# A change to a kernel

A Trainium2 kernel in raw Bass. Each change is traced through the code before it is run; then its result is given, and at the end why.

## The inputs

From the reference program:

~~~python
D_MODEL = 1024
BATCH = 1
SEQ = 256
DEPTH = 2
N_A_LAYERS = DEPTH // 2
N_B_LAYERS = DEPTH - N_A_LAYERS
Q_BLOCK = 128
NEG_INF = -1e30
NORM_EPS = 1e-6
NSA_HEADS = 16
NSA_GROUPS = 4
NSA_HPG = NSA_HEADS // NSA_GROUPS
NSA_DH = 64
CMP_BLOCK = 32
CMP_STRIDE = 16
CMP_HIDDEN = 256
SLC_BLOCK = 64
SLC_TOP = 16
WINDOW = 512
FORCE_SCORE = 1e4
NSA_IN_WIDTH = NSA_HEADS * NSA_DH + 6 * NSA_GROUPS * NSA_DH + 3 * NSA_HEADS
MLA_HEADS = 8
QK_NOPE = 128
QK_ROPE = 64
MLA_V = 128
Q_LORA = 384
KV_LORA = 256
ROPE_THETA = 10000.0
FFN_HIDDEN = -(-8 * D_MODEL // (3 * 256)) * 256
_gather_bg = jax.vmap(jax.vmap(lambda src, idx: src[idx]))
N_MIXERS = 2
D_FF = 2816
CONV_WIDTH = 31
N_HEADS = 8
HEAD_DIM = 64
QK_WIDTH = N_HEADS * 2 * HEAD_DIM
V_WIDTH = N_HEADS * 2 * HEAD_DIM
RMS_EPS = 1e-6
SUBLN_EPS = 1e-5
LN_EPS = 1e-5
N_CONV_LAYERS = (DEPTH + 1) // 2
N_ATTN_LAYERS = DEPTH // 2
_drawn_inputs = setup_inputs
def setup_inputs(seed=0):
    out = dict(first_inputs(seed))
    for name, value in second_inputs(seed + 1).items():
        if name != "x":
            out[name + "_2"] = value
    return out
def setup_inputs(seed=0):
    import zlib
    import numpy as np
    out = dict(_drawn_inputs(seed))
    spreads = {}
    factors = {'a_attn_norm': 3.271,
     'a_q_norm': 7.081,
     'a_kcmp_norm': 8.0,
     'a_kslc_norm': 8.0,
     'a_kwin_norm': 8.0,
     'a_cmp_pos_k': 8.0,
     'a_cmp_pos_v': 4.598,
     'a_cmp_k_b1': 8.0,
     'a_cmp_v_b1': 8.0,
     'kv_norm': 7.716,
     'kv_c_norm': 7.987,
     'kv_k_norm': 8.0,
     'b_attn_norm': 8.0,
     'b_q_a_norm': 8.0,
     'b_q_norm': 8.0,
     'conv_b_pw1_2': 21.299,
     'conv_ln_b_2': 22.686,
     'attn_lambda_q1_2': 30.94,
     'attn_subln_g_2': 21.968,
     'ffn_norm_pre_2': 6.706,
     'ffn_norm_post_2': 8.0,
     'mix_norm_pre_2': 4.996,
     'mix_norm_post_2': 6.871,
     'conv_b_dw_2': 8.0,
     'conv_ln_g_2': 8.0,
     'conv_b_pw2_2': 8.0,
     'attn_lambda_q2_2': 8.0,
     'attn_lambda_k2_2': 8.0}
    for name, (base, spread) in spreads.items():
        noise = np.random.default_rng([zlib.crc32(name.encode()), seed]).standard_normal(out[name].shape)
        drawn = base * np.exp(spread * noise) if base else spread * noise
        out[name] = jnp.asarray(drawn.astype(out[name].dtype))
    for name, factor in factors.items():
        out[name] = (out[name] * factor).astype(out[name].dtype)
    return out
~~~

## The kernel

This version passes the check below. Parts that the changes do not touch are left out, as marked.

~~~python
from contextlib import ExitStack
import numpy as np
import concourse.bass as bass
from concourse import mybir
ALU = mybir.AluOpType
ACT = mybir.ActivationFunctionType
F32 = mybir.dt.float32
F32R = mybir.dt.float32r
AX = mybir.AxisListType.X
P = 128
T = 256
NT = T // P
D = 1024
DC = D // P
EPS = 1e-6
LN_EPS = 1e-5
# ... lines 17 to 37 left out
AHEAD = 5
BEHIND = 3
H3 = 8
# ... lines 41 to 46 stand in the diff
U_QKV, U_WO, U_F6, U_END = 141, 149, 152, 174
UNITS = U_END + 2
COLS = [("attn_norm", 8), ("kv_norm", 8), ("b_attn_norm", 8), ("ffn_norm", 16), ("ffn_pre", 32),
# ... lines 50 to 57 left out
NCOLS = _at
# ... lines 59 to 61 left out
for _n, _w in (("ident", 128), ("ones", 128), ("causal", 512), ("mask", 512), ("dist", 512),
# ... lines 63 to 94 left out
        before = max([last.get(b, -1) for row in banks for b in row])
# ... lines 96 to 143 left out
def build(nc, stream, cols_d, rows_d, wide_d, taps_d, x_d, const_d, out_d):
    ctx = ExitStack()
    with ctx:
        def sb(name, shape, dt=F32):
            return ctx.enter_context(nc.sbuf_tensor(name, shape, dt))
        def sem(name):
            return ctx.enter_context(nc.semaphore(name))
        raw = sb("raw", [P, 2, UNIT])
        whi = sb("whi", [P, 2, UNIT], F32R)
        wlo = sb("wlo", [P, 2, UNIT], F32R)
        x = sb("x", [P, NT, D])
        xn = sb("xn", [P, NT, D])
        hthi = sb("hthi", [P, DC, T], F32R)
        htlo = sb("htlo", [P, DC, T], F32R)
# ... lines 158 to 160 left out
        hidhi = sb("hidhi", [P, 2, T], F32R)
        hidlo = sb("hidlo", [P, 2, T], F32R)
        wide = sb("wide", [P, 2, D])
        cols = sb("cols", [P, NCOLS])
# ... lines 165 to 176 left out
        lam = sb("lam", [P, 8])
# ... lines 178 to 180 left out
        bank = [ctx.enter_context(nc.psum_tensor(f"bank{i}", [P, 512], F32)) for i in range(8)]
        acc, tp, gub = bank[0:4], bank[4:6], bank[6:8]
        spare_banks = {RD[name] + 2 + j: (gub if name in INTO_GUB else acc)[j] for name in INTO_GUB + INTO_ACC for j in range(2)}
        def round_bank(r):
            return spare_banks.get(r, tp[r % 2])
        ident = const[:, KO["ident"]:KO["ident"] + P]
        ones = const[:, KO["ones"]:KO["ones"] + P]
        def col(name, i=0):
            return cols[:, CO[name] + i:CO[name] + i + 1]
# ... lines 190 to 196 left out
        conv_c = proj[:, 2304:4352].rearrange("p (c n) -> p c n", c=8)
        conv_s = proj[:, 4352:6400].rearrange("p (c n) -> p c n", c=8)
        conv_r = proj[:, 6400:6912].rearrange("p (c n) -> p c n", c=2)
        tap_w = {c: (tr[:, 2048 + 1024 * (c - BY_DVE):3072 + 1024 * (c - BY_DVE)] if c < 7 else att[:, 0:1024])
                 .rearrange("p (g q n) -> p g q n", g=STACK, q=SHIFTS) for c in range(BY_DVE, 8)}
        stacked = [v.rearrange("p (g n) -> p g n", g=STACK) for v in (
# ... lines 203 to 209 stand in the diff
        sq1 = att[:, 0:NT * 24 * 64].rearrange("p (t n) -> p t n", t=NT)
        blk = tr[:, 6144:6144 + 1920]
        kd = tr[:, 6144:8192].rearrange("p (t g d n) -> p t g d n", t=NT, g=8, d=2)
# ... lines 213 to 221 left out
        blkhi = hthi[:, :, :].rearrange("p c n -> p (c n)")[:, 0:1920]
        blklo = htlo[:, :, :].rearrange("p c n -> p (c n)")[:, 0:1920]
# ... lines 224 to 234 left out
        junk = [proj[:, 2304 + i * PITCH:2304 + (i + 1) * PITCH] for i in range(6)]
# ... lines 236 to 238 left out
        gate_up_bank = [b[:, :].rearrange("p (h n) -> p h n", h=2) for b in gub]
        s_sc = att[:, 0:1024].rearrange("p (i b n) -> p i b n", i=2, b=2)
        s_pr = att[:, 1024:2048].rearrange("p (i b n) -> p i b n", i=2, b=2)
# ... lines 242 to 247 stand in the diff
        s_hia, s_hib = sem("hi_a_done"), sem("hi_b_done")
        s_loa, s_lob = sem("lo_a_done"), sem("lo_b_done")
        s_usea, s_useb = sem("piece_a_used"), sem("piece_b_used")
        s_act, s_dve = sem("act_own"), sem("dve_own")
        s_x = sem("x_updated")
        s_std, s_rs = sem("std_done"), sem("rstd_done")
        s_gu, s_cgu = sem("gate_up_scaled"), sem("pw1_scaled")
        s_fin = sem("ffn_bank_finished")
        s_tr = sem("transposed")
        s_tf = [sem("transpose_bank_taken_0"), sem("transpose_bank_taken_1")]
        s_thi = sem("operand_hi_done")
        s_eva, s_evd = sem("step_taken_by_act"), sem("step_taken_by_dve")
        s_silu, s_hf, s_hh, s_hid = sem("silu_done"), sem("hidden_full"), sem("hidden_hi"), sem("hidden_done")
        s_fg = sem("gained_output_ready")
        s_half = sem("first_tile_done")
        s_sco, s_bia, s_exp, s_prob = sem("scores_done"), sem("scores_biased"), sem("exp_done"), sem("probs_done")
        s_pv = sem("values_summed")
        s_oh, s_ol, s_od = sem("output_hi_done"), sem("output_lo_done"), sem("output_taken")
        s_pss, s_phs = sem("post_square_summed"), sem("post_halves_added")
        s_pw, s_sig, s_glu = sem("pw1_gate_done"), sem("sigmoid_done"), sem("glu_done")
        s_out = sem("stored")
        s_tap, s_gtd = sem("tap_weights_loaded"), sem("gated_stored")
        s_stk = [sem(f"stacked_{i}") for i in range(SLOTS)]
        s_dw, s_cc = sem("chunk_convolved"), sem("chunk_biased")
        ev = {name: sem(name) for name in (
            "blk_ready", "sq1_ready", "ss1_ready", "qn_ready", "kd_ready",
            "hx_ready", "vz_ready", "gelu_in", "gelu_sig", "gelu_ready", "w2_done", "kcd_ready",
# ... lines 275 to 281 stand in the diff
        def pw1_ready(eng, u, m, c):
            if m == 0:
                eng.wait_ge(s_pw, sum(1 for w in PW1 for mm, q in enumerate(w) if mm == 0 and q % 2 and q <= 2 * c + 1))
            elif m == 1:
                eng.wait_ge(s_usea, u + 1)
            else:
                eng.wait_ge(s_useb, u + 1)
# ... lines 289 to 297 stand in the diff
            sp.dma_start(const[:, P:], const_d[:, P:NKEEP]).then_inc(s_ldk, 16)
            sp.dma_start(rows[:, :], rows_d[0].partition_broadcast(P)).then_inc(s_ldr, 16)
            sp.dma_start(biasc, const_d[:, NKEEP:NCONST]).then_inc(s_ldbc, 16)
            with sp.Fori(1, UNITS // 2) as i:
                for j in range(2):
                    sp.wait_ge(s_loa, i * 2 + (j - 1))
                    sp.dma_start(raw[:, j, 0:UA], stream[i * 2 + j, :, 0:UA]).then_inc(s_lda[j], 16)
                    sp.wait_ge(s_lob, i * 2 + (j - 1))
                    sp.dma_start(raw[:, j, UA:UNIT], stream[i * 2 + j, :, UA:UNIT]).then_inc(s_ldb[j], 16)
            for j in range(2):
                sp.wait_ge(s_lda[j], 16 * (UNITS // 2))
                sp.wait_ge(s_ldb[j], 16 * (UNITS // 2))
            for j in range(2):
                sp.wait_ge(s_x, 4 * UPDATES - 2 + 2 * j)
                sl = slice(j * 512, (j + 1) * 512)
                sp.dma_start(out_d.rearrange("(t p) n -> p t n", p=P)[:, :, sl], x[:, :, sl]).then_inc(s_out, 16)
            sp.wait_ge(s_out, 32)
        @block.gpsimd
        def _(pool):
# ... lines 317 to 322 left out
            for n in range(7):
                if n == 0:
                    pool.wait_ge(ev["cm1"], 1)
                if n == 2:
                    pool.wait_ge(s_ol, 16)
                    pool.wait_ge(s_x, 12)
# ... lines 329 to 354 left out
        def _(act):
            n = dict(own=0, thi=0)
            def own(ins):
                n["own"] += 1
                ins.then_inc(s_act, 1)
                act.wait_ge(s_act, n["own"])
            def hi_a(u, i=0):
                s = u % 2
                act.wait_ge(s_lda[s], i * 16 + 16 * (u // 2 + 1))
                if u >= 2:
                    act.wait_ge(s_usea, i * 2 + (u - 1))
                nc.scalar.activation(whi[:, s, 0:UA], raw[:, s, 0:UA], ACT.Copy).then_inc(s_hia, 1)
            def hi_b(u, i=0):
                s = u % 2
                act.wait_ge(s_ldb[s], i * 16 + 16 * (u // 2 + 1))
                if u >= 2:
                    act.wait_ge(s_useb, i * 2 + (u - 1))
                nc.scalar.activation(whi[:, s, UA:UNIT], raw[:, s, UA:UNIT], ACT.Copy).then_inc(s_hib, 1)
# ... lines 373 to 387 left out
            def evict(u, dst, m):
# ... lines 389 to 391 left out
                for j, (c, w) in enumerate(STEPS[u][2]):
                    ins = nc.scalar.activation(dst(0, u, c, w), acc[banks[0][j]][:, 0:w], ACT.Copy, scale=rs[:, NORM:NORM + 1])
                ins.then_inc(s_eva, 1)
            def sqrt_table():
                nc.scalar.activation(lam[:, 6:7], ident[:, 0:1], ACT.Sqrt)
            def sqrt(name, cnt, dim, eps, at=0):
# ... lines 398 to 400 left out
                nc.scalar.activation(std[0:r, at:at + cnt], ss[0:r, at:at + cnt], ACT.Sqrt,
                                     scale=1.0 / dim, bias=eps).then_inc(s_std, 1)
# ... lines 403 to 421 stand in the diff
                                                   scale=1.0 if gain is None else gain)
                    ins.then_inc(s_thi, 1)
            def ffn(fi, m):
                f = FUNITS[fi]
# ... lines 426 to 431 stand in the diff
                    act.wait_ge(s_gu, i * 2 + (FC * fi + j + 1))
                    nc.scalar.activation(sg[:, j, :], gu[:, j, 0:T], ACT.Silu).then_inc(s_silu, 1)
# ... lines 434 to 467 left out
            def attention(kind, besides={}):
                base, cnt = ITEM0[kind], NITEM[kind]
                def post(i):
                    g = base + i
                    if kind == "nsa" and i % 4 == 3:
                        act.wait_ge(s_pv, g + 1)
                        nc.scalar.activation(hthi[:, i // 4, :], gub[(i // 4) % 2][:, 0:T], ACT.Copy).then_inc(s_oh, 1)
                    if kind == "mla":
                        act.wait_ge(s_pv, g + 1)
                        nc.scalar.activation(hthi[:, i, :], gub[i % 2][:, 0:T], ACT.Copy).then_inc(s_oh, 1)
# ... lines 478 to 488 left out
                for i in range(cnt + LAG):
# ... lines 490 to 492 left out
                    if i < cnt:
                        act.wait_ge(s_bia, g + 1)
                        act.wait_ge(s_tr, item_round(kind, i - 2) + 1 if i >= 2 else RD[kind])
                        for b in range(2):
                            nk = {"nsa": P * (i % 2 + 1), "mla": P * (b + 1), "diff": T}[kind]
                            ins = nc.scalar.activation(s_pr[:, g % 2, b, 0:nk], s_sc[:, g % 2, b, 0:nk], ACT.Exp,
                                                       scale=1.0 if kind == "nsa" else -1.0,
                                                       bias=nmax[:, g % 2, b:b + 1],
                                                       accum_out=lsum[:, g % 2, b:b + 1])
                        ins.then_inc(s_exp, 1)
                    if 1 <= i <= cnt:
# ... lines 504 to 506 left out
                        if g >= 2:
                            act.wait_ge(s_pv, g - 1)
# ... lines 509 to 518 stand in the diff
                    r = RD["kcvc"] + 1
                    act.wait_ge(s_tr, r + 1)
                    for b in range(2):
                        src = tp[r % 2][64 * b:64 * b + 64, :].rearrange("p (a n) -> p a n", a=2)
                        nc.scalar.activation(kc2[0:64, 1, :, b, :], src, ACT.Copy)
                        ins = nc.scalar.activation(kc2[64:128, 1, :, b, 0:T - 1], src[:, :, 1:T], ACT.Copy)
                    ins.then_inc(s_tf[r % 2], 1)
            hi_b(U_CMP)
            hi_a(U_CMP + 1)
            act.wait_ge(s_evd, plan[U_IN + 6][3])
            act.wait_ge(s_eva, plan[U_IN + 6][2])
# ... lines 530 to 546 left out
            for q in range(4):
                ins = nc.scalar.activation(att[:, q * GJ:(q + 1) * GJ], tp[r % 2][:, q * GJ:(q + 1) * GJ], ACT.Identity,
                                           bias=col("b1", q))
# ... lines 550 to 605 left out
            operand("op_bq", [(c, col("b_attn_norm", c)) for c in range(DC)], U_KVA + 1,
                    after_first=lambda: evict(U_KVA, lambda t, u, c, w: kva[:, t, c:c + w], 2))
# ... lines 608 to 664 left out
            for r in range(4):
                rr = RD["k2"] + r
                act.wait_ge(s_tr, rr + 1)
                nc.scalar.activation(kT2[:, 2 * r:2 * r + 2, :], tp[rr % 2][:, :].rearrange("p (a n) -> p a n", a=2),
                                     ACT.Copy, scale=col("knope")).then_inc(s_tf[rr % 2], 1)
            for r in range(2):
                rr = RD["kpe"] + r
                act.wait_ge(s_tr, rr + 1)
                nc.scalar.activation(kpT[:, 2 * r:2 * r + 2, :], tp[rr % 2][:, :].rearrange("p (a n) -> p a n", a=2),
                                     ACT.Copy).then_inc(s_tf[rr % 2], 1)
# ... lines 675 to 690 left out
            def biased(c):
                act.wait_ge(s_dw, c - BY_DVE + 1)
                nc.scalar.activation(conv_c[:, c, :], conv_bank[c], ACT.Identity, bias=col("b_dw", c)).then_inc(s_cc, 1)
            for w, chunks in enumerate(PW1):
                u = U_PW1 + w
                if w > 0:
                    hi_b(u)
                hi_a(u + 1)
                if w == 0:
                    norm(5)
                for q in chunks:
                    if q % 2:
                        c = q // 2
                        act.wait_ge(s_cgu, c + 1)
                        nc.scalar.activation(sg[:, c % 2, :], gu[:, c % 2, T:2 * T], ACT.Sigmoid,
                                             bias=col("b_pw1", 8 + c)).then_inc(s_sig, 1)
# ... lines 707 to 709 left out
                biased(c)
            for q in range(4):
                act.wait_ge(ev["centred"], q + 1)
# ... lines 713 to 720 stand in the diff
                for c in (2 * q, 2 * q + 1):
                    ins = nc.scalar.activation(conv_s[:, c, :], conv_c[:, c, :], ACT.Silu, scale=col("ln_g", c),
                                               bias=col("ln_b", c))
                own(ins)
                h = slice(2 * q, 2 * q + 2)
                nc.scalar.activation(hthi[:, h, :], conv_s[:, h, :], ACT.Copy).then_inc(ev["conv_hi"], 1)
            mixer_out(U_PW2)
            post_mixer(1)
            hi_b(U_F4)
            operand("op_f4", [(c, col("ffn_pre", 8 + c)) for c in range(DC)], U_F4)
            ffn(3, 6)
# ... lines 732 to 738 stand in the diff
            operand("op_qkv", [(c, col("mix_pre", 8 + c)) for c in range(DC)], U_QKV)
            def k3_copies(first):
                act.wait_ge(ev["kz_zeroed"], 2)
                for r in (first, first + 1):
                    rr = RD["k3"] + r
                    act.wait_ge(s_tr, rr + 1)
                    for m in range(2):
                        ins = nc.scalar.activation(
                            kz[m * 64:(m + 1) * 64, m, 2 * r:2 * r + 2, :],
                            tp[rr % 2][m * 64:(m + 1) * 64, :].rearrange("p (a n) -> p a n", a=2), ACT.Copy)
                    ins.then_inc(s_tf[rr % 2], 1)
            for u in range(U_QKV, U_QKV + 8):
                step(u, lambda t, u, c, w: p3[:, t, (u - U_QKV) * PITCH + c:(u - U_QKV) * PITCH + c + w], 8, u == U_QKV)
                if u == U_QKV + 1:
                    act.wait_ge(ev["lam_sum"], 1)
                    nc.scalar.activation(lam[:, 2:4], lam[:, 0:2], ACT.Exp).then_inc(ev["lam_exp"], 1)
# ... lines 755 to 767 left out
        def _(pe):
# ... lines 769 to 775 left out
            def busy(cnt, of=hthi, out=gub[1]):
                for _ in range(cnt):
                    nc.tensor.matmul(out[:, 0:T], of[:, 0, 0:P], of[:, 1, :], start=True, stop=True)
# ... lines 779 to 788 left out
            def operand(name, src, nchunks):
                rounds(name, (nchunks + 1) // 2, P,
                       lambda q: [(P, P, src(t, 2 * q + j)) for j in range(min(2, nchunks - 2 * q)) for t in range(NT)])
# ... lines 792 to 806 left out
            def operand_in_two(name, src, there, spare=(0, 0)):
# ... lines 808 to 820 left out
                busy(spare[0], hidhi)
                one(0)
                one(1)
                busy(spare[1], hidhi)
                return hi_ready, all_turned, lo_ready
            def x_operand_in_two(name, m):
                def there(q):
# ... lines 828 to 834 stand in the diff
                def there(q):
# ... lines 836 to 842 stand in the diff
                r = RD[name]
                pe.wait_ge(s_rs, RSTD[f"n{m}"] + 1)
                bank_free(r)
                for t in range(NT):
                    ins = nc.tensor.matmul(tp[r % 2][:, t * P:(t + 1) * P],
                                           rs[:, NORM + t:NORM + t + 1].to_broadcast([P, P]), ident, start=True, stop=True)
# ... lines 849 to 853 left out
            def step(u, k0=0, ready=None):
# ... lines 855 to 860 left out
                pe.wait_ge(s_loa, u + 1)
                used_a = b_ready = False
                for k in range(kk):
# ... lines 864 to 868 left out
                    for t in range(NT):
                        for j, (c, w) in enumerate(pieces):
                            sl = slice(k * pitch + c, k * pitch + c + w)
                            lhs = slice(t * P, (t + 1) * P)
                            ins = mm3(acc[banks[t][j]][:, 0:w], hthi[:, k0 + k, lhs], htlo[:, k0 + k, lhs],
                                      whi[:, s, sl], wlo[:, s, sl], k == 0, k == kk - 1)
                    if (k + 1) * pitch >= UA and not used_a:
# ... lines 876 to 878 left out
            def step_in_two(u, ready):
                hi_ready, all_turned, lo_ready = ready
                kk, pitch, pieces = STEPS[u]
                s, w = u % 2, pieces[-1][1]
                banks, before, _, _ = plan[u]
# ... lines 884 to 893 stand in the diff
                    for t in range(NT):
                        sl, lhs = slice(k * pitch, k * pitch + w), slice(t * P, (t + 1) * P)
                        nc.tensor.matmul(acc[banks[t][0]][:, 0:w], hthi[:, k, lhs], whi[:, s, sl], start=k == 0, stop=False)
                        nc.tensor.matmul(acc[banks[t][0]][:, 0:w], hthi[:, k, lhs], wlo[:, s, sl], start=False, stop=False)
                    if k == 1:
                        all_turned()
                for k in range(kk):
                    lo_ready(k)
                    for t in range(NT):
                        sl, lhs = slice(k * pitch, k * pitch + w), slice(t * P, (t + 1) * P)
                        ins = nc.tensor.matmul(acc[banks[t][0]][:, 0:w], htlo[:, k, lhs], whi[:, s, sl], start=False,
                                               stop=k == kk - 1)
                    if (k + 1) * pitch >= UA and k * pitch < UA:
                        ins.then_inc(s_usea, 1)
                ins.then_inc(s_useb, 1)
            def step_by_tile(u, hi, lo, k0):
# ... lines 910 to 912 left out
                pe.wait_ge(s_loa, u + 1)
# ... lines 914 to 929 left out
            def gate_up_first(f, ready):
                hi_ready, all_turned, lo_ready = ready
                s = f % 2
                pe.wait_ge(s_loa, f + 1)
                for k in range(DC):
                    hi_ready(k)
                    for half in range(2):
                        out, at = gub[0][:, half * T:(half + 1) * T], half * 1024 + k * P
                        nc.tensor.matmul(out, whi[:, s, at:at + P], hthi[:, k, :], start=k == half == 0, stop=False,
                                         skip_group_check=True)
                        nc.tensor.matmul(out, wlo[:, s, at:at + P], hthi[:, k, :], start=False, stop=False,
                                         skip_group_check=True)
                    if k == 1:
                        all_turned()
                for k in range(DC):
                    lo_ready(k)
                    for half in range(2):
                        out, at = gub[0][:, half * T:(half + 1) * T], half * 1024 + k * P
                        ins = nc.tensor.matmul(out, whi[:, s, at:at + P], htlo[:, k, :], start=False, stop=k == DC - 1,
                                               skip_group_check=True)
                ins.then_inc(s_usea, 1)
            def gate_up(f, c, i=0, halfway=None):
                s, b = (f + c) % 2, c % 2
                pe.wait_ge(s_loa, i * 2 + (f + c + 1))
# ... lines 954 to 961 left out
            def down(f, fi, c, i=0, start=False, stop=False):
# ... lines 963 to 965 left out
                for j in range(2):
                    for t in range(NT):
                        lhs, sl = slice(t * P, (t + 1) * P), slice(UA + j * 512, UA + (j + 1) * 512)
                        nc.tensor.matmul(acc[2 * t + j][:, :], hidhi[:, b, lhs], whi[:, s, sl], start=start, stop=False,
                                         skip_group_check=True)
                        nc.tensor.matmul(acc[2 * t + j][:, :], hidhi[:, b, lhs], wlo[:, s, sl], start=False, stop=False,
                                         skip_group_check=True)
# ... lines 973 to 988 left out
            def down_prev(f, fi, i):
# ... lines 990 to 992 left out
                for t in range(NT):
                    for j in range(2):
                        lhs, sl = slice(t * P, (t + 1) * P), slice(UA + j * 512, UA + (j + 1) * 512)
                        for a, w in ((hidhi, whi), (hidhi, wlo), (hidlo, whi)):
                            ins = nc.tensor.matmul(acc[2 * t + j][:, :], a[:, 1, lhs], w[:, s, sl], start=False, stop=False,
                                                   skip_group_check=True)
# ... lines 999 to 1079 left out
            pe.wait_ge(s_ldi, 16)
# ... lines 1081 to 1083 left out
            pe.wait_ge(s_eva, plan[U_IN + 3][2])
            pe.wait_ge(s_evd, plan[U_IN + 3][3])
# ... lines 1086 to 1091 left out
            for w in range(3):
                u = U_CMP + w
                s = u % 2
                for m in range(12 if w < 2 else 8):
                    e = 12 * w + m
                    v = e // 16
                    if m == 0:
                        pe.wait_ge(s_loa, u + 1)
# ... lines 1100 to 1215 left out
            for w, chunks in enumerate(PW1):
                u = U_PW1 + w
                s = u % 2
                pe.wait_ge(s_loa, u + 1)
# ... lines 1220 to 1249 left out
            mean_of(range(4, 6))
            convolve(7)
            mean_of(range(6, 8)).then_inc(ev["mean_done"], 1)
# ... lines 1253 to 1261 stand in the diff
            ffn(3, 6)
            ffn(4, 7)
            step_in_two(U_QKV, x_operand_in_two("op_qkv", 8))
# ... lines 1265 to 1276 left out
            busy(24, hidhi, acc[3])
# ... lines 1278 to 1283 left out
        def _(dve):
            n = dict(own=0)
            V = nc.vector
            def own(ins):
                n["own"] += 1
                ins.then_inc(s_dve, 1)
                dve.wait_ge(s_dve, n["own"])
            def lo_a(u, i=0):
                s = u % 2
                dve.wait_ge(s_hia, i * 2 + (u + 1))
                V.tensor_tensor(wlo[:, s, 0:UA], raw[:, s, 0:UA], whi[:, s, 0:UA].bitcast(F32), ALU.subtract)\
                    .then_inc(s_loa, 1)
# ... lines 1296 to 1322 left out
            def add_steps(first):
                for u in range(first, first + 3):
                    step(u)
                    a, w = (u - first) * PITCH, STEPS[u][2][0][1]
                    for t in range(NT):
                        ins = V.tensor_tensor(x[:, t, a:a + w], x[:, t, a:a + w], acc[plan[u][0][t][0]][:, 0:w], ALU.add)
                        if u == first + 2:
                            ins.then_inc(s_x, 2)
                    if u < first + 2:
                        ins.then_inc(s_evd, 1)
            def rstd(name, cnt, r=P, at=0):
                dve.wait_ge(s_std, RSTD[name] + 1)
                V.reciprocal(rs[0:r, at:at + cnt], std[0:r, at:at + cnt]).then_inc(s_rs, 1)
# ... lines 1336 to 1338 left out
                copied_rows(name)
            def copied_rows(name):
                r = RD[name]
# ... lines 1342 to 1352 stand in the diff
                                                     scalar=gain, in1=hi[:, dst, :].bitcast(F32),
                                                     op0=ALU.mult, op1=ALU.subtract)
                    ins.then_inc(s_tf[r % 2], 1)
            both = rb[:, :].unsqueeze(1).to_broadcast([P, 2, T])
            def ffn(fi, m):
                f = FUNITS[fi]
                def chunk(j, i=0, first=False):
                    lo_a(f + j + 1, i)
# ... lines 1361 to 1372 left out
                    V.tensor_copy(hidhi[:, j, :], hidf[:, j, :]).then_inc(s_hh, 1)
# ... lines 1374 to 1381 left out
            def add_ffn(f):
                for j in range(2):
                    for t in range(NT):
# ... lines 1385 to 1389 left out
                        V.tensor_tensor(x[:, t, sl], x[:, t, sl], acc[2 * t + j][:, :], ALU.add).then_inc(s_x, 1)
            def post_ffn(k, row):
# ... lines 1392 to 1411 left out
                for j in range(2):
                    for t in range(NT):
                        add_scaled(t, slice(j * 512, (j + 1) * 512)).then_inc(s_x, 1)
# ... lines 1415 to 1417 left out
            def add_first_half(k):
                for q in range(2):
# ... lines 1420 to 1422 left out
                    ins.then_inc(s_x, 1)
            def add_second_half(k):
                dve.wait_ge(s_fg, POST_BASE[k] + POST_PIECES[k])
                for t in range(NT):
                    add_scaled(t, slice(512, 1024)).then_inc(s_x, 1)
# ... lines 1428 to 1456 left out
            def attention(kind, besides={}):
                base, cnt = ITEM0[kind], NITEM[kind]
                def bias(i):
# ... lines 1460 to 1508 left out
                def post(i):
                    if kind == "nsa" and i % 4 == 3:
                        c = i // 4
                        dve.wait_ge(s_oh, c + 1)
                        V.tensor_tensor(htlo[:, c, :], gub[c % 2][:, 0:T], hthi[:, c, :].bitcast(F32), ALU.subtract)\
                            .then_inc(s_ol, 1)
                    if kind == "mla":
                        dve.wait_ge(s_oh, 8 + i + 1)
                        V.tensor_tensor(htlo[:, i, :], gub[i % 2][:, 0:T], hthi[:, i, :].bitcast(F32), ALU.subtract)\
                            .then_inc(s_ol, 1)
                for i in range(cnt + LAG):
                    if i < cnt:
                        bias(i)
                    if 1 <= i <= cnt:
                        probs(i - 1)
                    if i in besides:
# ... lines 1525 to 1533 stand in the diff
                    for half in range(2):
                        src = kc2[:, v, :, :, :].rearrange("p a b n -> p (a b) n").rearrange("p g (j c r) -> p g j c r", c=8, r=2)
                        src = src[:, :, half:half + NCMP, :, 0].rearrange("p g j c -> p c g j")
                        at = (v * 16 + half * 8) * GJ
                        pos = cols[:, CO["pos"] + v * 16 + half * 8:CO["pos"] + v * 16 + half * 8 + 8]
                        ins = V.tensor_tensor(blk[:, at:at + 8 * GJ].rearrange("p (c g j) -> p c g j", c=8, g=G1), src,
                                              pos.unsqueeze(2).unsqueeze(3).to_broadcast([P, 8, G1, NCMP]), ALU.add)
                own(ins)
            for u in range(U_IN, U_IN + 7):
                step(u, lambda t, u, c, w: p1[:, t, (u - U_IN) * PITCH + c:(u - U_IN) * PITCH + c + w], 0, u == U_IN,
                     blocks if u == U_IN + 5 else None)
                if u == U_IN + 4:
                    r = RD["kcvc"]
                    dve.wait_ge(s_tr, r + 1)
                    for b in range(2):
                        src = tp[r % 2][64 * b:64 * b + 64, :].rearrange("p (a n) -> p a n", a=2)
# ... lines 1550 to 1553 left out
            for v in range(2):
                h = slice(v * 16 * GJ, (v + 1) * 16 * GJ)
                own(V.tensor_copy(blkhi[:, h], blk[:, h]))
                V.tensor_tensor(blklo[:, h], blk[:, h], blkhi[:, h].bitcast(F32), ALU.subtract).then_inc(ev["blk_ready"], 1)
# ... lines 1558 to 1585 left out
            for r in range(4):
                rr = RD["q1"] + r
                dve.wait_ge(s_tr, rr + 1)
                V.tensor_scalar(qT[:, 2 * r:2 * r + 2, :], tp[rr % 2][:, :].rearrange("p (a n) -> p a n", a=2),
                                col("q_norm"), DH ** -0.5, ALU.mult, ALU.mult).then_inc(s_tf[rr % 2], 1)
# ... lines 1591 to 1713 left out
            for r in range(4):
                rr = RD["q2"] + r
                dve.wait_ge(s_tr, rr + 1)
                V.tensor_scalar(qT[:, 2 * r:2 * r + 2, :], tp[rr % 2][:, :].rearrange("p (a n) -> p a n", a=2),
                                col("qnope"), None, ALU.mult).then_inc(s_tf[rr % 2], 1)
# ... lines 1719 to 1749 left out
            for w, chunks in enumerate(PW1):
# ... lines 1751 to 1755 left out
                for m, q in enumerate(chunks):
                    if q % 2:
# ... lines 1758 to 1762 left out
                        V.scalar_tensor_tensor(out=conv_u[:, c, PAD:PAD + T], in0=gu[:, c % 2, 0:T], scalar=col("b_pw1", c),
# ... lines 1764 to 1769 left out
            dve.wait_ge(ev["mean_done"], 1)
            mean = mean_bank.unsqueeze(1).to_broadcast([P, 2, T])
            for q in range(4):
# ... lines 1773 to 1784 stand in the diff
                    dve.wait_ge(ev["conv_hi"], q)
                    V.tensor_tensor(htlo[:, h, :], conv_s[:, h, :], hthi[:, h, :].bitcast(F32), ALU.subtract)\
                        .then_inc(ev["conv_lo"], 1)
            dve.wait_ge(s_ldw[1], 16)
            mixer_out(U_PW2, 1, 2, lambda sl: wide[:, 1, sl])
            operand("op_f4", [(c, col("ffn_pre", 8 + c)) for c in range(DC)])
            ffn(3, 6)
            post_ffn(2, 3)
            operand("op_f5", [(c, col("ffn_pre", 16 + c)) for c in range(DC)])
# ... lines 1794 to 1796 left out
            operand("op_qkv", [(c, col("mix_pre", 8 + c)) for c in range(DC)])
            lv = rows[:, RO["lambda"]:RO["lambda"] + 256].rearrange("p (a b n) -> p a b n", a=2, b=2)
            own(V.tensor_tensor(lamt[:, :].rearrange("p (a n) -> p a n", a=2), lv[:, :, 0, :], lv[:, :, 1, :], ALU.mult))
            V.tensor_reduce(lam[:, 0:2], lamt[:, :].rearrange("p (a n) -> p a n", a=2), AX, ALU.add).then_inc(ev["lam_sum"], 1)
# ... lines 1801 to 1830 left out
def chunks(w, pitch=None):
# ... lines 1832 to 1948 left out
~~~

## The check

Each version is built for the chip and then run in the instruction-level simulator with its race detector on. The run must end, and the outputs must be finite and agree with the reference within bounds. A version can fail by a data race, a semaphore race, a deadlock, NaN or inf, wrong values, a read of memory that it has not written, or a refusal by the build. The simulator fills memory that was never written with NaN and refuses most reads of bytes that still belong to an earlier tile. The race detector takes semaphore waits and drains, with what follows from them, as order. Queue order serves between TensorE's matmuls and transposes, except in the row-tile case below; on another engine it does not order a compute instruction's write after an earlier compute instruction's read, whatever the distance. It also counts as data races, when nothing orders them, two engines on one PSUM bank and 32-partition quadrant, reads included; two matmuls from different row tiles of one tiling mode into one bank and quadrant; and two Pool instructions in which different Q7 cores both read or both write the same 16 partitions, the cores being counted from each operand's start partition. A wait on an engine's compute instruction covers its earlier compute instructions. Most reads of SBUF or PSUM bytes last written under another tensor's name are refused, padding included.

## Change 1, to the kernel above

~~~diff
--- before.py
+++ after.py
@@ -41,6 +41,7 @@
 LAMBDA_INIT = 0.8 - 0.6 * float(np.exp(-0.3))
 UNIT, UA = 3072, 2048
 PITCH = UNIT // DC
+U0 = 2 * PITCH
 U_IN, U_CMP, U_OUT, U_F1 = 0, 7, 10, 13
 U_KVA, U_QA, U_KVB, U_QB, U_MO, U_F2 = 35, 36, 37, 39, 41, 44
 U_F3, U_PW1, U_PW2, U_F4, U_F5 = 66, 88, 94, 97, 119
@@ -203,7 +204,7 @@
             xn[:, :, :].rearrange("p t n -> p (t n)")[:, 0:STACK * UPITCH], proj[:, 4352:4352 + STACK * UPITCH], att[:, 1024:1024 + STACK * UPITCH])]
         gated = nc.dram_tensor("gated", (8, P, UPITCH), F32, kind="Internal").ap()
         conv_bank = {c: acc[(c - BY_DVE) % 4][:, (c - BY_DVE) // 4 * T:((c - BY_DVE) // 4 + 1) * T] for c in range(BY_DVE, 8)}
-        mean_bank, var_bank = tp[0][:, 0:T], tp[1][:, 0:T]
+        mean_bank, var_cols, root_bank = tp[0][:, 0:T], tp[1][:, 0:NT], tp[0][:, T:2 * T]
         diff_o = proj[:, 0:NT * D].rearrange("p (t n) -> p t n", t=NT)
         qT = tr[:, 0:2048].rearrange("p (c n) -> p c n", c=8)
         kz = tr[:, 2048:6144].rearrange("p (m g n) -> p m g n", m=2, g=8)
@@ -242,6 +243,8 @@
         s_pt = att[:, 2048:3072].rearrange("p (i n) -> p i n", i=2)
         s_ldx, s_ldc, s_ldk, s_ldr = sem("x_loaded"), sem("cols_loaded"), sem("const_loaded"), sem("rows_loaded")
         s_ldi, s_ldbc = sem("identity_loaded"), sem("compressed_bias_loaded")
+        s_ldn, s_ld0 = sem("first_gain_loaded"), sem("first_rows_loaded")
+        s_hi0, s_lo0 = sem("first_rows_hi"), sem("first_rows_lo")
         s_lda = [sem("piece_a_loaded_0"), sem("piece_a_loaded_1")]
         s_ldb = [sem("piece_b_loaded_0"), sem("piece_b_loaded_1")]
         s_ldw = [sem("wide_loaded_0"), sem("wide_loaded_1")]
@@ -275,7 +278,7 @@
             "gates_ready", "cs0", "cs1", "cm0", "cm1", "ce0", "ce1", "cp0", "cp1", "kz_zeroed",
             "ckv_ready", "qa_ready", "k2_sq", "k2_ss", "q2_sq", "q2_ss", "k2n_ready", "q2n_ready", "kpe_ready",
             "qpe_ready", "conv_early", "mean_done", "centred", "sq_ready", "var_done",
-            "conv_std", "lny_ready", "conv_hi", "conv_lo",
+            "conv_std", "conv_rstd", "conv_rows", "lny_ready", "conv_hi", "conv_lo",
             "lam_sum", "lam_exp", "sub_ready")}
         plan = projection_plan()
         block = ctx.enter_context(nc.Block())
@@ -289,9 +292,12 @@
         @block.sync
         def _(sp):
             sp.dma_start(const[:, 0:P], const_d[:, 0:P]).then_inc(s_ldi, 16)
-            sp.dma_start(x[:, :, :], x_d.rearrange("(t p) n -> p t n", p=P)).then_inc(s_ldx, 16)
-            sp.dma_start(raw[:, 0, 0:UA], stream[0, :, 0:UA]).then_inc(s_lda[0], 16)
-            sp.dma_start(cols[:, :], cols_d).then_inc(s_ldc, 16)
+            sp.dma_start(cols[:, 0:DC], cols_d[:, 0:DC]).then_inc(s_ldn, 16)
+            sp.dma_start(x[:, :, 0:512], x_d.rearrange("(t p) n -> p t n", p=P)[:, :, 0:512]).then_inc(s_ldx, 16)
+            sp.dma_start(raw[:, 0, 0:U0], stream[0, :, 0:U0]).then_inc(s_ld0, 16)
+            sp.dma_start(x[:, :, 512:], x_d.rearrange("(t p) n -> p t n", p=P)[:, :, 512:]).then_inc(s_ldx, 16)
+            sp.dma_start(raw[:, 0, U0:UA], stream[0, :, U0:UA]).then_inc(s_lda[0], 16)
+            sp.dma_start(cols[:, DC:], cols_d[:, DC:]).then_inc(s_ldc, 16)
             sp.dma_start(raw[:, 0, UA:UNIT], stream[0, :, UA:UNIT]).then_inc(s_ldb[0], 16)
             sp.dma_start(raw[:, 1, 0:UA], stream[1, :, 0:UA]).then_inc(s_lda[1], 16)
             sp.dma_start(raw[:, 1, UA:UNIT], stream[1, :, UA:UNIT]).then_inc(s_ldb[1], 16)
@@ -403,19 +409,21 @@
             def norm(m):
                 for t in range(NT):
                     if m == 0:
-                        act.wait_ge(s_ldx, 16)
+                        act.wait_ge(s_ldx, 32)
                     else:
                         act.wait_ge(s_x, 4 * m + t - 1)
                     ins = nc.scalar.activation(xn[:, t, :], x[:, t, :], ACT.Square, accum_out=ss[:, NORM + t:NORM + t + 1])
                 own(ins)
                 sqrt(f"n{m}", 2, D, EPS, NORM)
-            def operand(name, chunks, free, after_first=None, out=hthi):
+            def operand(name, chunks, free, after_first=None, out=hthi, between={}):
                 if free:
                     act.wait_ge(s_useb, free)
                 for a in range(0, len(chunks), 2):
                     r = RD[name] + a // 2
                     if a == 2 and after_first is not None:
                         after_first()
+                    if a in between:
+                        between[a]()
                     act.wait_ge(s_tr, r + 1)
                     for j, (dst, gain) in enumerate(chunks[a:a + 2]):
                         ins = nc.scalar.activation(out[:, dst, :], round_bank(r)[:, j * T:(j + 1) * T], ACT.Copy,
@@ -426,6 +434,8 @@
                 def chunk(j, i=0, first=False):
                     if first:
                         norm(m)
+                        if f == U_F5:
+                            hi_b(f)
                     else:
                         hi_a(f + j + 1, i)
                         hi_b(f + j, i)
@@ -509,10 +519,16 @@
                         nc.scalar.activation(s_pt[:, g % 2, 0:w], tp[r % 2][:, 0:w], ACT.Copy).then_inc(s_tf[r % 2], 1)
                     if i in besides:
                         besides[i]()
-            hi_a(0)
+            def first_rows():
+                act.wait_ge(s_ld0, 16)
+                nc.scalar.activation(whi[:, 0, 0:U0], raw[:, 0, 0:U0], ACT.Copy).then_inc(s_hi0, 1)
+                act.wait_ge(s_ldn, 16)
+                act.wait_ge(s_ldi, 16)
+            def further_rows():
+                act.wait_ge(s_lda[0], 16)
+                nc.scalar.activation(whi[:, 0, U0:UA], raw[:, 0, U0:UA], ACT.Copy).then_inc(s_hia, 1)
+            operand("op_attn", [(c, col("attn_norm", c)) for c in range(DC)], 0, between={0: first_rows, 4: further_rows})
             act.wait_ge(s_ldc, 16)
-            act.wait_ge(s_ldi, 16)
-            operand("op_attn", [(c, col("attn_norm", c)) for c in range(DC)], 0)
             for u in range(U_IN, U_IN + 7):
                 step(u, lambda t, u, c, w: p1[:, t, (u - U_IN) * PITCH + c:(u - U_IN) * PITCH + c + w], 0, u == U_IN)
                 if u == U_IN + 4:
@@ -713,8 +729,8 @@
                 h = slice(2 * q, 2 * q + 2)
                 nc.scalar.activation(conv_s[:, h, :], conv_c[:, h, :], ACT.Square).then_inc(ev["sq_ready"], 1)
             act.wait_ge(ev["var_done"], 1)
-            nc.scalar.activation(conv_r[:, 0, :], var_bank, ACT.Sqrt, bias=LN_EPS)\
-                .then_inc(ev["conv_std"], 1)
+            nc.scalar.activation(conv_r[:, 0, 0:NT], var_cols, ACT.Sqrt, bias=LN_EPS).then_inc(ev["conv_std"], 1)
+            nc.scalar.activation(lam[:, 6:7], ident[:, 0:1], ACT.Silu)
             act.wait_ge(s_useb, U_PW2)
             for q in range(4):
                 act.wait_ge(ev["lny_ready"], q + 1)
@@ -732,7 +748,6 @@
             post_ffn(2, U_F4)
             hi_a(U_F5 + 1)
             operand("op_f5", [(c, col("ffn_pre", 16 + c)) for c in range(DC)], U_F5)
-            hi_b(U_F5)
             ffn(4, 7)
             post_ffn(3, U_F5)
             hi_b(U_QKV)
@@ -828,7 +843,7 @@
                     if m in AFTER_POST:
                         pe.wait_ge(s_x, 4 * m - 3 + (0, 1, 3, 3)[q])
                     elif q % 2 == 0:
-                        pe.wait_ge(s_x, 4 * m - 2 + q) if m else pe.wait_ge(s_ldx, 16)
+                        pe.wait_ge(s_x, 4 * m - 2 + q) if m else pe.wait_ge(s_ldx, 16 + 8 * q)
                 return operand_in_two(name, lambda t, c: x[:, t, c * P:(c + 1) * P], there,
                                       (18, 2) if m in AFTER_POST else (0, 0))
             def x_operand(name, m):
@@ -836,7 +851,7 @@
                     if m in AFTER_POST:
                         pe.wait_ge(s_x, 4 * m - 3 + (0, 1, 3, 3)[q])
                     elif q % 2 == 0:
-                        pe.wait_ge(s_x, 4 * m - 2 + q) if m else pe.wait_ge(s_ldx, 16)
+                        pe.wait_ge(s_x, 4 * m - 2 + q) if m else pe.wait_ge(s_ldx, 16 + 8 * q)
                 return operand_ahead(name, lambda t, c: x[:, t, c * P:(c + 1) * P], there,
                                      (18, 10) if m in AFTER_POST else (0, 0))
             def norm_rows(name, m):
@@ -884,10 +899,15 @@
                 if before >= 0:
                     pe.wait_ge(s_eva, plan[before][2])
                     pe.wait_ge(s_evd, plan[before][3])
-                pe.wait_ge(s_loa, u + 1)
+                if u == U_IN:
+                    pe.wait_ge(s_lo0, 1)
+                else:
+                    pe.wait_ge(s_loa, u + 1)
                 b_ready = False
                 for k in range(kk):
                     hi_ready(k)
+                    if u == U_IN and k == 2:
+                        pe.wait_ge(s_loa, 1)
                     if k * pitch + w > UA and not b_ready:
                         pe.wait_ge(s_lob, u + 1)
                         b_ready = True
@@ -1253,9 +1273,17 @@
             for c in range(8):
                 if c % 2 == 0:
                     pe.wait_ge(ev["sq_ready"], c // 2 + 1)
-                ins = nc.tensor.matmul(var_bank, ones, conv_s[:, c, :], start=c == 0, stop=c == 7)
+                for t in range(NT):
+                    ins = nc.tensor.matmul(var_cols[:, t:t + 1], conv_s[:, c, t * P:(t + 1) * P], ones[:, 0:1],
+                                           start=c == t == 0, stop=c == 7, skip_group_check=True)
             ins.then_inc(ev["var_done"], 1)
-            busy(40, hidhi)
+            busy(4, hidhi)
+            pe.wait_ge(ev["conv_rstd"], 1)
+            for t in range(NT):
+                ins = nc.tensor.matmul(root_bank[:, t * P:(t + 1) * P], conv_r[:, 1, t:t + 1].to_broadcast([P, P]), ident,
+                                       start=True, stop=True)
+            ins.then_inc(ev["conv_rows"], 1)
+            busy(20, hidhi)
             step(U_PW2, ready=lambda k: pe.wait_ge(ev["conv_lo"], k // 2 + 1) if k % 2 == 0 else None)
             for u in range(U_PW2 + 1, U_PW2 + 3):
                 step(u)
@@ -1342,11 +1370,13 @@
                 dve.wait_ge(s_tr, r + 1)
                 V.tensor_copy(rb[:, :], tp[r % 2][:, 0:T]).then_inc(s_tf[r % 2], 1)
                 dve.wait_ge(s_tf[r % 2], r // 2 + 1)
-            def operand(name, chunks, after_first=None, hi=hthi, lo=htlo):
+            def operand(name, chunks, after_first=None, hi=hthi, lo=htlo, between={}):
                 for a in range(0, len(chunks), 2):
                     r = RD[name] + a // 2
                     if a == 2 and after_first is not None:
                         after_first()
+                    if a in between:
+                        between[a]()
                     dve.wait_ge(s_thi, OPN[name] + a // 2 + 1)
                     for j, (dst, gain) in enumerate(chunks[a:a + 2]):
                         ins = V.scalar_tensor_tensor(out=lo[:, dst, :], in0=round_bank(r)[:, j * T:(j + 1) * T],
@@ -1525,9 +1555,15 @@
                         besides[i]()
                     if i >= LAG:
                         post(i - LAG)
-            lo_a(0)
+            def first_rows():
+                dve.wait_ge(s_hi0, 1)
+                V.tensor_tensor(wlo[:, 0, 0:U0], raw[:, 0, 0:U0], whi[:, 0, 0:U0].bitcast(F32), ALU.subtract).then_inc(s_lo0, 1)
+                dve.wait_ge(s_ldn, 16)
+            def further_rows():
+                dve.wait_ge(s_hia, 1)
+                V.tensor_tensor(wlo[:, 0, U0:UA], raw[:, 0, U0:UA], whi[:, 0, U0:UA].bitcast(F32), ALU.subtract).then_inc(s_loa, 1)
+            operand("op_attn", [(c, col("attn_norm", c)) for c in range(DC)], between={0: first_rows, 4: further_rows})
             dve.wait_ge(s_ldc, 16)
-            operand("op_attn", [(c, col("attn_norm", c)) for c in range(DC)])
             def blocks():
                 dve.wait_ge(s_tf[(RD["kcvc"] + 1) % 2], (RD["kcvc"] + 1) // 2 + 1)
                 for v in range(2):
@@ -1773,12 +1809,13 @@
                 h = slice(2 * q, 2 * q + 2)
                 V.tensor_tensor(conv_c[:, h, :], conv_c[:, h, :], mean, ALU.subtract).then_inc(ev["centred"], 1)
             dve.wait_ge(ev["conv_std"], 1)
-            own(V.reciprocal(conv_r[:, 1, :], conv_r[:, 0, :]))
+            V.reciprocal(conv_r[:, 1, 0:NT], conv_r[:, 0, 0:NT]).then_inc(ev["conv_rstd"], 1)
             dve.wait_ge(ev["centred"], 4)
+            dve.wait_ge(ev["conv_rows"], 1)
             for q in range(5):
                 if q < 4:
                     h = slice(2 * q, 2 * q + 2)
-                    V.tensor_tensor(conv_c[:, h, :], conv_c[:, h, :], conv_r[:, 1, :].unsqueeze(1).to_broadcast([P, 2, T]),
+                    V.tensor_tensor(conv_c[:, h, :], conv_c[:, h, :], root_bank.unsqueeze(1).to_broadcast([P, 2, T]),
                                     ALU.mult).then_inc(ev["lny_ready"], 1)
                 if q >= 1:
                     h = slice(2 * q - 2, 2 * q)
~~~

### Trace

1. The hunks, in order.
 - U0 = 2 * PITCH = 768 columns.
 - `var_bank` becomes `var_cols = tp[1][:, 0:2]`; new `root_bank = tp[0][:, 256:512]`, beside `mean_bank = tp[0][:, 0:256]`.
 - New semaphores s_ldn, s_ld0, s_hi0, s_lo0, and events conv_rstd, conv_rows.
 - SP: cols split at 8, x split at column 512 (both halves on s_ldx), raw unit 0 split at 768.
 - ACT: `norm(0)` waits s_ldx 32; `operand` gains `between`; `hi_b(U_F5)` moves behind `norm(7)`; unit 0 is converted in two parts; variance root on 2 columns; a Silu into lam[:, 6:7].
 - PE: s_ldx waits of 16 + 8 * q; unit 0 waits s_lo0 and then s_loa; variance matmuls with N = 1; two broadcast matmuls into root_bank; fewer busy matmuls.
 - DVE: `between`, unit 0 in two parts, reciprocal of 2 columns, multiply by root_bank.

2. Unit 0 of the weights. PITCH is 384, so rows k = 0 and 1 occupy columns 0 to 767, which is exactly U0. ACT waits s_ld0 16, writes whi[:, 0, 0:768] and raises s_hi0. DVE waits s_hi0 1, writes wlo and raises s_lo0. PE waits s_lo0 1 before k = 0, and `if u == U_IN and k == 2: pe.wait_ge(s_loa, 1)` comes before column 768. s_hia and s_loa still rise once each for unit 0, so later targets such as `i * 2 + (u + 1)` keep their counts. SP's refill of slot 0 (i = 1, j = 0) waits s_loa 1; that increment sits on DVE's later part and covers its earlier part too. Bytes and counts agree.

3. Can `between` deadlock? PE issues rounds 0 and 1 with `one(0)` and `one(1)` before the step. At a = 4 ACT waits only s_lda[0], already past round 1. At a = 4 DVE waits only s_hia 1 from that ACT work. Neither needs PE to pass k = 2, so the wait on s_loa 1 is fed. The first-row parts depend only on DMAs that SP issues without waiting. No cycle in the printed lines.

4. Column gains. `cols[:, 0:DC]` is 8 columns, and `("attn_norm", 8)` is the first entry of COLS, so s_ldn 16 covers `col("attn_norm", c)` for c = 0 to 7. Both engines wait s_ldn in first_rows before that use and s_ldc after the operand. s_ldn and s_ldc receive one DMA each, so 16 identifies its transfer.

5. x halves. SP issues `x[:, :, 0:512] ... .then_inc(s_ldx, 16)`, then the raw first-row load, then `x[:, :, 512:] ... .then_inc(s_ldx, 16)`. No wait stands between them, so both x transfers may be in flight together. PE's first target at q = 0 is 16 + 0 = 16, and at q = 2 it is 32. Chunks 0 to 3 read columns 0 to 511, so the intended meaning of 16 is "first half landed". Does 16 mean that?

6. The Trainium skill's DMA page says a DMA raises its semaphore by up to 16 separate increments from engines that finish independently, and that completion is not FIFO per issuing engine. It describes this very case: with two DMAs in flight sharing one semaphore, early completions of the later one can fill the count for the earlier. For example 10 increments from the first half and 6 from the second give 16 while six engines' share of the first half is outstanding. Queue position on SP does not close this.

7. Might another wait cover the first half before PE reads it? The q = 0 path has only `pe.wait_ge(s_ldx, 16 + 8 * q)`; `pe.wait_ge(s_ldi, 16)` concerns the identity and comes from a DMA issued earlier. s_ld0 is another transfer, waited on by ACT. ACT's norm waits for 32, the full total, which is sound, but PE transposes rounds 0 and 1 without depending on it. The wait for 16 stays ambiguous. In contrast s_out collects two DMAs but is waited at 32 only, and s_lda[j] has a new load issued only after s_loa shows that the previous one was consumed. The old s_ldx had a single DMA. So the hazard is new: different increments can meet PE's wait, and the transposing read of x is unordered with the first DMA as a consequence.

8. Variance columns. `start=c == t == 0` is true only at c = 0, t = 0. That clears bits over tp[1]; t = 1 at c = 0 finds its column's bit clear and overwrites; later c accumulate. lhsT is conv_s [128 channels, 128 tokens], rhs `ones[:, 0:1]`, output [128 tokens, 1]. Each token's value is the same scaled sum that the old version broadcast across partitions, and bias LN_EPS is unchanged.

9. root_bank. DVE raises conv_rstd after its four centring reads of mean_bank; PE waits conv_rstd 1 before writing tp[0]. This closes the PE and DVE bank overlap. lhsT is rstd broadcast, rhs the identity, so out[m, n] = rstd[n], token along the free dimension as needed. The second `start=True` clears bits, not the first half's data. DVE waits conv_rows 1 before reading, with conv_c as its only other tensor input, so it has one PSUM input. Before PE finishes U_PW2 it waits conv_lo 4, which follows DVE's last root_bank read, so subsequent PE work on tp[0] is ordered. ACT's read of var_cols ends at conv_std, which leads to conv_rstd and PE.

10. The dropped `own` on the reciprocal: its reader is now PE, ordered by conv_rstd. The Silu result in lam[:, 6:7] is scratch also used by `sqrt_table`; the wait on var_done covers ACT work before the squares, and the later `own(ins)` covers the Silu. ACT does not read lam[:, 6:7] in the printed lines.

11. `hi_b(U_F5)` now follows norm(7). That norm waits s_x 27 and 28, updates which come from DVE's post_ffn before op_f5, and ACT's own counter. None needs hi_b(U_F5), so the shift adds no cycle in the printed lines; the order inside `chunk` on DVE is partly left out.

12. Weighing. The convolution and unit 0 changes trace clean. The fault met first is at the very start: PE's wait for s_ldx 16 while two 16-count DMAs on that semaphore are in flight. It is structural rather than a rare path, and it is named by the wait that different increments can meet; the data race on x follows from it. A detector that took SP's transfers as finishing in order would miss it, which leaves some chance of a pass. The forecast is a semaphore race.

Verdict before the run: it fails with a semaphore race (chance of passing: 17 in 100).

### Result

The version failed with a semaphore race.

~~~text
SemaphoreRace: PE (I-1849) waits for semaphore $100 x_loaded >= 16, which can be met by SP (I-54) (incremented it to 16) and also by SP (I-56) (incremented it to 32): on hardware the wait may pass after either.
~~~

## Trying a fix

Steps 5 to 7 found this fault: PE (I-1849) waits for $100 x_loaded >= 16, and SP's I-54 and I-56 are the two x halves that can both feed it. The second half needs its own semaphore, awaited at 16 by PE's later rounds and ACT's norm.

~~~diff
--- before.py
+++ after.py
@@ -245,4 +245,5 @@
         s_ldi, s_ldbc = sem("identity_loaded"), sem("compressed_bias_loaded")
         s_ldn, s_ld0 = sem("first_gain_loaded"), sem("first_rows_loaded")
+        s_ldx2 = sem("x_second_half_loaded")
         s_hi0, s_lo0 = sem("first_rows_hi"), sem("first_rows_lo")
         s_lda = [sem("piece_a_loaded_0"), sem("piece_a_loaded_1")]
@@ -296,5 +297,5 @@
             sp.dma_start(x[:, :, 0:512], x_d.rearrange("(t p) n -> p t n", p=P)[:, :, 0:512]).then_inc(s_ldx, 16)
             sp.dma_start(raw[:, 0, 0:U0], stream[0, :, 0:U0]).then_inc(s_ld0, 16)
-            sp.dma_start(x[:, :, 512:], x_d.rearrange("(t p) n -> p t n", p=P)[:, :, 512:]).then_inc(s_ldx, 16)
+            sp.dma_start(x[:, :, 512:], x_d.rearrange("(t p) n -> p t n", p=P)[:, :, 512:]).then_inc(s_ldx2, 16)
             sp.dma_start(raw[:, 0, U0:UA], stream[0, :, U0:UA]).then_inc(s_lda[0], 16)
             sp.dma_start(cols[:, DC:], cols_d[:, DC:]).then_inc(s_ldc, 16)
@@ -410,5 +411,6 @@
                 for t in range(NT):
                     if m == 0:
-                        act.wait_ge(s_ldx, 32)
+                        act.wait_ge(s_ldx, 16)
+                        act.wait_ge(s_ldx2, 16)
                     else:
                         act.wait_ge(s_x, 4 * m + t - 1)
@@ -844,5 +846,5 @@
                         pe.wait_ge(s_x, 4 * m - 3 + (0, 1, 3, 3)[q])
                     elif q % 2 == 0:
-                        pe.wait_ge(s_x, 4 * m - 2 + q) if m else pe.wait_ge(s_ldx, 16 + 8 * q)
+                        pe.wait_ge(s_x, 4 * m - 2 + q) if m else pe.wait_ge(s_ldx2 if q else s_ldx, 16)
                 return operand_in_two(name, lambda t, c: x[:, t, c * P:(c + 1) * P], there,
                                       (18, 2) if m in AFTER_POST else (0, 0))
@@ -852,5 +854,5 @@
                         pe.wait_ge(s_x, 4 * m - 3 + (0, 1, 3, 3)[q])
                     elif q % 2 == 0:
-                        pe.wait_ge(s_x, 4 * m - 2 + q) if m else pe.wait_ge(s_ldx, 16 + 8 * q)
+                        pe.wait_ge(s_x, 4 * m - 2 + q) if m else pe.wait_ge(s_ldx2 if q else s_ldx, 16)
                 return operand_ahead(name, lambda t, c: x[:, t, c * P:(c + 1) * P], there,
                                      (18, 10) if m in AFTER_POST else (0, 0))
~~~

Each x half now has one semaphore with one DMA, so 16 can only mean that half has landed. PE takes s_ldx at q = 0 and s_ldx2 at q = 2, and ACT's norm takes both. The new risks are one more semaphore and a left-out wait on s_ldx. The printed convolution and first-unit handoffs look ordered, but a fault hidden behind the first remains possible, so passing is likely, not certain. Chance of passing: 84 in 100.

The patched version passed the check.

The run confirms the cause under the check; the patched version was not run on a chip. The patch cures the fault: 16 on either semaphore now stands for one transfer. PE's early start on the first half stays, and no order beyond what the reads need is added. That `x_operand` is ever called with m = 0 is not shown, so its edit, which no run tested alone, is not proven necessary.

## Why change 1 failed

A wait that is meant to show that one DMA has landed is sound only if every increment on its semaphore that it does not count is ordered after the wait or after the increments that it counts. Here the second half's increments are ordered after neither. The Trainium skill's DMA page gives the ground: engines finish independently, and a later DMA's early completions can fill an earlier one's count. On a chip PE could then transpose parts of x that have not landed. Before the change `s_ldx` had one DMA.

The trace in hindsight. The forecast was right. Steps 5 to 7 decided it and hold. The result settles step 12's doubt whether the checker would take SP's transfers as finishing in order: it did not. The patched version leaves the convolution, column-gain, unit 0 and `hi_b(U_F5)` changes as they are and passes, which supports steps 2 to 4 and 8 to 11 under the check. Step 11 rested partly on left-out DVE lines, and step 4 on the left-out start of the column offsets.

To carry over. When one load is split into two DMAs so that a consumer can start early, check whether both raise the same semaphore while in flight: a wait for the first 16 does not identify the first transfer, so each part needs its own semaphore, or a wait for the full total, or an order in which the second DMA is issued only after the first has completed or after that wait has passed.
